# A change to a kernel

A Trainium2 kernel in raw Bass. Each change is traced through the code before it is run; then its result is given, and at the end why.

## The inputs

From the reference program:

~~~python
D_MODEL = 1024
BATCH = 1
SEQ = 512
DEPTH = 2
DEC_BATCH = 8
DEC_SEQ = 4
PAST_LEN = 2048
PAGE_SIZE = 128
N_EVEN = (DEPTH + 1) // 2
N_ODD = DEPTH // 2
CONV_K = 3
EPS = 1e-6
A_WIDTH = D_MODEL // 2
B_HEADS = 8
B_KV_HEADS = 2
B_GROUP = B_HEADS // B_KV_HEADS
B_HEAD_DIM = (D_MODEL // 2) // B_HEADS
WINDOW = 128
AB_SPLITS = [A_WIDTH, 2 * A_WIDTH, 3 * A_WIDTH, 3 * A_WIDTH + B_HEADS * B_HEAD_DIM,
             3 * A_WIDTH + (B_HEADS + B_KV_HEADS) * B_HEAD_DIM]
D_IN_AB = 3 * A_WIDTH + (B_HEADS + 2 * B_KV_HEADS) * B_HEAD_DIM
D_MIX_AB = A_WIDTH + B_HEADS * B_HEAD_DIM
C_HEADS = 8
C_DK = 128
C_DV = D_MODEL // C_HEADS
C_DK_T = C_HEADS * C_DK
C_DV_T = C_HEADS * C_DV
D_IN_C = 2 * C_DK_T + 2 * C_DV_T
HGRN_CHUNK = 64
D_FF = ((8 * D_MODEL // 3 + 255) // 256) * 256
kernel_name = 'hybrid_shortconv_swa_hgrn2_convffn_step'
_drawn_inputs = setup_inputs
def setup_inputs(seed: int = 0) -> dict:
    key = jax.random.key(seed)
    ks = jax.random.split(key, 24)
    f32 = jnp.float32
    def nrm(k, shape, scale=1.0):
        return scale * jax.random.normal(k, shape, f32)
    win_buf = min(WINDOW, PAST_LEN)
    return {
        'x_prompt': nrm(ks[0], (BATCH, SEQ, D_MODEL)),
        'x_sample': nrm(ks[1], (DEC_BATCH, DEC_SEQ, D_MODEL)),
        'state_conv_a': nrm(ks[2], (N_EVEN, DEC_BATCH, CONV_K - 1, A_WIDTH)),
        'cache_swa_k': nrm(ks[3], (N_EVEN, DEC_BATCH, win_buf, B_KV_HEADS, B_HEAD_DIM)),
        'cache_swa_v': nrm(ks[4], (N_EVEN, DEC_BATCH, win_buf, B_KV_HEADS, B_HEAD_DIM)),
        'state_hgrn': nrm(ks[5], (N_ODD, DEC_BATCH, C_HEADS, C_DK, C_DV), 0.3),
        'state_ffn_conv': nrm(ks[6], (DEPTH, DEC_BATCH, CONV_K - 1, D_FF), 0.5),
        'norm_mix_pre': 1.0 + nrm(ks[7], (DEPTH, D_MODEL), 0.02),
        'norm_mix_post': 1.0 + nrm(ks[8], (DEPTH, D_MODEL), 0.02),
        'norm_ffn_pre': 1.0 + nrm(ks[9], (DEPTH, D_MODEL), 0.02),
        'norm_ffn_post': 1.0 + nrm(ks[10], (DEPTH, D_MODEL), 0.02),
        'w_in_ab': nrm(ks[11], (N_EVEN, D_MODEL, D_IN_AB), D_MODEL ** -0.5),
        'conv_a_w': nrm(ks[12], (N_EVEN, CONV_K, A_WIDTH), CONV_K ** -0.5),
        'attn_sinks': nrm(ks[13], (N_EVEN, B_HEADS)),
        'w_out_ab': nrm(ks[14], (N_EVEN, D_MIX_AB, D_MODEL), D_MIX_AB ** -0.5),
        'w_in_c': nrm(ks[15], (N_ODD, D_MODEL, D_IN_C), D_MODEL ** -0.5),
        'hgrn_lb_logits': nrm(ks[16], (DEPTH, C_DK_T)),
        'hgrn_norm_g': 1.0 + nrm(ks[17], (N_ODD, C_DV), 0.02),
        'w_out_c': nrm(ks[18], (N_ODD, C_DV_T, D_MODEL), C_DV_T ** -0.5),
        'w_ffn_up': nrm(ks[19], (DEPTH, D_MODEL, 2 * D_FF), D_MODEL ** -0.5),
        'ffn_conv_w': nrm(ks[20], (DEPTH, CONV_K, D_FF), CONV_K ** -0.5),
        'w_ffn_down': nrm(ks[21], (DEPTH, D_FF, D_MODEL), D_FF ** -0.5),
    }
def setup_inputs(seed=0):
    import zlib
    import numpy as np
    out = dict(_drawn_inputs(seed))
    spreads = {}
    factors = {'norm_ffn_post': 2.914, 'hgrn_norm_g': 5.283}
    for name, (base, spread) in spreads.items():
        noise = np.random.default_rng([zlib.crc32(name.encode()), seed]).standard_normal(out[name].shape)
        drawn = base * np.exp(spread * noise) if base else spread * noise
        out[name] = __import__('jax').numpy.asarray(drawn.astype(out[name].dtype))
    for name, factor in factors.items():
        out[name] = (out[name] * factor).astype(out[name].dtype)
    return out
~~~

## The kernel

This version passes the check below. Parts that the changes do not touch are left out, as marked.

~~~python
from contextlib import ExitStack
import numpy as np
import concourse.bass as bass
from concourse import mybir
F32 = mybir.dt.float32
F32R = mybir.dt.float32r
I32 = mybir.dt.int32
ALU = mybir.AluOpType
ACT = mybir.ActivationFunctionType
AX_X = mybir.AxisListType.X
P = 128
D = 1024
TP, NB, TS = 512, 8, 4
# ... lines 14 to 27 left out
NCH = TP // CH
# ... lines 29 to 32 left out
PHASES = [("in_ab", 18, 8), ("out_ab", 8, 8), ("up0", 2 * KF, 8), ("down0", 2 * KD, KFH),
# ... lines 34 to 52 left out
def half_of(m):
    n, h = divmod(m, 2)
    kt = [k for name, u, k in PHASES if UNIT0[name] <= n < UNIT0[name] + u][0]
    first = (kt + 1) // 2
    return n, h, (0, first)[h], (first, kt - first)[h]
# ... lines 58 to 105 left out
def build(nc, dram):
# ... lines 107 to 113 left out
    with ctx:
        x = sb("x", [P, KD, T])
        rstd = sb("rstd", [P, T])
        S = [sb(f"scratch{i}", [P, T]) for i in range(4)]
# ... lines 118 to 134 left out
        with ExitStack() as at:
# ... lines 136 to 143 left out
            with ExitStack() as a:
# ... lines 145 to 170 left out
                with ExitStack() as b:
# ... lines 172 to 181 left out
                    kt = sb("kt", [P, NCH, P], F32, b)
                    kt_s = sb("kt_s", [3 * NB * TS, P], F32R, b)
# ... lines 184 to 195 left out
        A = [bank(f"aux{i}") for i in range(4)]
# ... lines 197 to 239 left out
        names = ("fl_ready", "sig_ready", "ff_ready", "lf_ready", "G_ready", "eG_ready", "qG_ready",
                 "kd_diff", "kd_exp", "kd_ready", "lev_diff", "lev_exp", "lev_ready", "diag_diff", "diag_exp",
                 "diag_ready", "al_done", "al_taken", "al_copied", "u_done", "us_done", "st_ready", "oc_done",
                 "osq_ready", "ostat_done", "ors_ready", "og_ready", "oy_ready", "oy_hi", "oy_lo",
                 "kdT_done", "kdT_hi", "kdT_copied", "v_hi", "v_lo", "vcT_done", "vcT_copied", "vbd_ready", "gn_ready",
                 "sg_ready", "gs_ready", "s0_scaled", "snew_ready", "lb_ready", "lb_done")
        C = {n: sem(n) for n in names}
# ... lines 247 to 260 left out
        R0, R1, R2 = [slice(i * NB * TS, (i + 1) * NB * TS) for i in range(3)]
# ... lines 262 to 317 left out
        def _(pe):
            def half(m, off, out, moving, kt_base, start, stop, tile_waits=None, ks=None, signal=1, ts=(0, 1), done=None):
                n, half_, _, kts = half_of(m + off if isinstance(off, int) else m)
                slot = slot_of(n) if isinstance(off, int) else n % 2
                if ks is None or 0 in ks:
                    pe.wait_ge(lo_ready, m + 1 + off)
                for k in ks or range(kts):
                    wc = slice(half_at(slot, half_) + k * P, half_at(slot, half_) + (k + 1) * P)
                    kk_ = kt_base + k
                    if tile_waits is not None:
# ... lines 328 to 335 left out
                if done is not None:
# ... lines 337 to 533 left out
                            half(2 * (UNIT0[name] + u) + e, 8 * i, u % 2, h, 4 * e, e == 0, e == 1)
                first_pair(name, norm)
                third_unit(name, norm // 2)
                half(2 * (UNIT0[name] + 2) + 1, 0, 0, h, 4, False, True)
                up(0, (3,))
                with pe.Fori(1, KF // 2) as i:
                    up(i, range(4))
                name = f"down{layer}"
                def down(i, peeled_first):
                    for tile in range(2):
                        pe.wait_ge(evac, TILE0[name] + tile - 1 + 2 * i)
                        if isinstance(i, int) and i == KD // 2 - 1 and tile == 1:
                            n = UNIT0[name] + 2 * KD - 2
                            last_tile([n, n + 1], (g_hi, g_lo), norm + 1)
                            continue
                        for r in range(2):
                            if peeled_first and tile == 0:
                                pe.wait_ge(g_ready, CA + KF * layer + (KFH, KF)[r])
                            for e in range(2):
                                half(2 * (UNIT0[name] + 2 * tile + r) + e, 8 * i, tile, (g_hi, g_lo),
                                     KFH * r + 6 * e, r == 0 and e == 0, r == 1 and e == 1)
                down(0, True)
                with pe.Fori(1, KD // 2 - 1) as i:
                    down(i, False)
                down(KD // 2 - 1, False)
                if layer == 1:
                    stats(norm + 1, 1)
            ffn(0)
            def levels(hd, which):
                b = (1, 2, 3, 0, 1)[which]
                lhs, rhs = (E2, E1) if which == 0 else (lev[which - 1], lev[which - 1])
                for c in range(NCH):
                    cs = slice(c * CH, (c + 1) * CH)
                    if which == 1:
                        mm = pe.matmul(A[b][64 * (c % 2):64 * (c % 2) + 64, 64 * (c // 2):64 * (c // 2) + 64],
                                       lhs[:, c * CH:c * CH + 64], lhs[:, c * CH + 64:(c + 1) * CH], start=True, stop=True)
                    elif which == 2:
                        for n in range(2):
                            at, col = 32 * (2 * n + c % 2), c * CH + 64 * n
                            mm = pe.matmul(A[b][at:at + 32, 32 * (c // 2):32 * (c // 2) + 32], lhs[:, col:col + 32],
                                           lhs[:, col + 32:col + 64], start=True, stop=True)
                    else:
                        for n in range(4):
                            rows, block = slice(32 * n, 32 * n + 32), slice(c * CH + 32 * n, c * CH + 32 * n + 32)
                            out, moving = A[b][rows, block], rhs[:, block]
                            if which:
                                out = A[b][rows, c * 64 + 16 * n:c * 64 + 16 * n + 16]
                                moving = later(moving, SPANS[which - 1])
                            mm = pe.matmul(out, lhs[:, block], moving, start=True, stop=True)
                mm.then_inc(C["al_done"], 1)
            def hgrn_tick(t, prev, cur):
                if prev is not None:
                    if t == 0:
                        pe.wait_ge(C["diag_ready"], 2 * prev + 2)
                        pe.wait_ge(C["kdT_copied"], prev + 1)
                        levels(prev, 0)
                        pe.wait_ge(C["v_hi"], prev + 1)
                        pe.matmul(A[3][0:NB * TS, 0:NB * TS], E2[:, TP:T], E1[:, TP:T], start=True, stop=True
                                  ).then_inc(C["al_done"], 1)
# ... lines 593 to 607 stand in the diff
                        pe.wait_ge(C["vbd_ready"], prev + 1)
                        for z in range(2):
                            pe.matmul(A[z][:, :], kt_s[:], vbd[:, 4 * z:4 * z + 4, :], start=True, stop=True
                                      ).then_inc(C["us_done"], 1)
                        pe.wait_ge(C["qG_ready"], prev + 1)
                        pe.wait_ge(state0_in, 16 * prev + 16)
                        for c in range(NCH):
                            cs = slice(c * CH, (c + 1) * CH)
                            mm = pe.matmul(A[3][:, cs], vt[:, c, :], AT[:, cs], start=True, stop=c == 0)
                            if c:
                                mm = pe.matmul(A[3][:, cs], Sst[:, c - 1, :], qG[:, cs], start=False, stop=True)
                        pe.matmul(A[2][:, 0:NB * TS], vt_s[:], AT_s[:], start=True, stop=False,
                                  skip_group_check=True)
                        for b in range(NB):
                            for i in range(4):
                                rows = slice(32 * i, 32 * i + 32)
                                mm = pe.matmul(A[2][rows, b * TS:(b + 1) * TS], S0[:, b, rows],
                                               qG[:, TP + b * TS:TP + (b + 1) * TS],
                                               start=False, stop=True, skip_group_check=True)
                        mm.then_inc(C["oc_done"], 1)
                    if t == 4:
                        pe.wait_ge(C["snew_ready"], 2 * prev + 2)
                        pe.wait_ge(C["osq_ready"], prev + 1)
                        pe.matmul(A[0][:, 0:H], ones[:], S[2][:, 0:H], start=True, stop=True)
# ... lines 632 to 638 stand in the diff
                        for c in range(NCH):
                            pe.transpose(A[0][:, c * P:(c + 1) * P], kd[:, c * CH:(c + 1) * CH], ident[:])
                        pe.transpose(A[1][0:NB * TS, 0:P], kd[:, TP:T], ident[:]).then_inc(C["kdT_done"], 1)
                    if t == 6:
                        pe.wait_ge(evac, tile("in_c", 2) + 4 * cur)
                        if prev is not None:
                            pe.wait_ge(C["og_ready"], prev + 1)
                        for c in range(NCH):
                            pe.transpose(A[3][:, c * P:(c + 1) * P], vv[:, c * CH:(c + 1) * CH], ident[:])
                        pe.transpose(A[2][0:NB * TS, 0:P], vv[:, TP:T], ident[:]).then_inc(C["vcT_done"], 1)
            def head(hd, prev, units):
                for u in units:
                    pe.wait_ge(evac, TILE0["in_c"] + u - 1 + 4 * hd)
                    for e in range(2):
                        if prev is None and (u, e) == (2, 0):
                            third_unit("in_c", 2)
                        else:
                            half(2 * (UNIT0["in_c"] + u) + e, 8 * hd, u % 2, h, 4 * e, e == 0, e == 1)
                        hgrn_tick(2 * u + e, prev, hd)
            first_pair("in_c", 4)
            head(0, None, (2, 3))
            with pe.Fori(1, HEADS) as hd:
                head(hd, hd - 1, range(4))
            def yc_ready(k):
                return (C["oy_lo"], k + 1)
            m = 2 * UNIT0["out_c"]
            for u in range(2):
                pe.wait_ge(evac, TILE0["out_c"] + u - 1)
                for e in range(2):
                    for t in ((0,), (1, 2), (3,), (4,))[2 * u + e]:
                        hgrn_tick(t, HEADS - 1, None)
                    half(m + 2 * u + e, 0, u, (y_hi, y_lo), 4 * e, e == 0, False, yc_ready if u == 0 else None,
                         ks=range(4 - e), signal=int(m + 2 * u + e == m))
            for u in range(2):
                half(m + 2 * u + 1, 0, u, (y_hi, y_lo), 4, False, True, yc_ready if u == 0 else None,
                     ks=[3], signal=1 + u)
            out_phase("out_c", (y_hi, y_lo), 5, None, first=2)
            ffn(1)
        @block.scalar
        def _(act):
            step = Steps(act_step)
            def split(m, off):
                s = m + off if isinstance(off, int) else m
                if s >= 2 * UNITS:
                    return
                n, h_, kt0, kts = half_of(s)
                if h_ == 0:
                    act.wait_ge(raw_ready[n % 4], 16 * ((m // 2) // 4 + 1) + (off * 2))
                slot = n % 2
                if isinstance(off, int):
                    slot = slot_of(n)
                    slot_free(n, h_, s)
                else:
                    act.wait_ge(half_done, m - 3 + off)
                cols, to = slice(kt0 * P, (kt0 + kts) * P), half_at(slot, h_)
                act.copy(w_hi[slot][:, to:to + kts * P], raw[n % 4][:, cols]).then_inc(hi_ready, 1)
            def slot_free(n, h_, s):
                for out, up in (("out_ab", "up0"), ("out_c", "up1")):
                    u = n - UNIT0[out]
# ... lines 698 to 723 left out
            def norm_root(norm, out, t):
# ... lines 725 to 727 left out
                step.mark(act.activation(out[:, cols(t)], src, ACT.Ln, bias=eps[:], scale=1.0 / (32 * D if pre else D)))
                step.wait(act)
                act.activation(out[:, cols(t)], out[:, cols(t)], ACT.Exp, scale=-0.5).then_inc(rstd_ready, 1)
            def sums_out(pre, t):
                act.wait_ge(sq_summed, 2 * pre - 1 + t)
                act.copy(S[2][:, cols(t)], A[2 + t][:, 0:H]).then_inc(sums_taken, 1)
# ... lines 734 to 762 left out
            def probs_copied(s):
                act.wait_ge(pT_done, s + 2)
                if s < 0:
                    act.copy(pT_s[:].rearrange("p a b -> p (a b)"), A[2][:, 0:2 * P]).then_inc(pT_copied, 1)
                    act.copy(pT_n[:].rearrange("p a b -> p (a b)"), A[3][0:TS, 0:2 * P]).then_inc(pT_copied, 1)
# ... lines 768 to 770 left out
                if s < 2:
                    act.copy(pT[:, 1, :], A[3][:]).then_inc(pT_copied, 2)
                    return
                for c in range(2):
                    act.copy(pT[:, c, :], A[2 + c][:]).then_inc(pT_copied, 1)
# ... lines 776 to 782 left out
            def attention_hi(s):
                act.wait_ge(o_done, s + 2)
                if s < 0:
                    for g in range(2):
# ... lines 787 to 789 left out
                        i_ = act.copy(dst, src.rearrange("p b (j t) -> p b j t", j=GRP))
# ... lines 791 to 793 left out
                act.copy(y_hi[:, 2 * pair:2 * pair + 2, n * WIN:(n + 1) * WIN],
# ... lines 795 to 802 left out
            def vT(part):
                act.wait_ge(vT_done, part + 1)
                if part == 0:
                    act.copy(vtok[:].rearrange("p a b -> p (a b)"), A[2][:]).then_inc(vT_copied, 1)
                else:
                    b = slice(4 * part - 4, 4 * part)
                    act.copy(vnew[:, b, :].rearrange("p a b -> p (a b)"), A[4 - part][0:TS, :]).then_inc(vT_copied, 1)
            for m in range(1, 36):
# ... lines 811 to 824 left out
                if m >= 12 and r == 5:
                    act.wait_ge(evac, tile("in_ab", 8 + 3 * c))
                    act.copy(y_hi[:, GRP + c, :], S[0][:]).then_inc(g_hi_ready, 1)
# ... lines 828 to 929 left out
            def ffn(layer):
                name = f"up{layer}"
                def up(i, s_off, first=False):
                    for u in range(2):
                        pair = CA + KF * layer + u + 2 * i
                        for t in range(4):
# ... lines 936 to 950 left out
                            if t == 3:
                                if first and u == 0:
                                    act.wait_ge(rescaled, RESCALED[name] + 2)
                                else:
                                    act.wait_ge(evac, tile(name, 2 * u + 1) + 4 * i)
                                act.copy(g_hi[:, u + 2 * i, :], S[3][:]).then_inc(g_hi_ready, 1)
                up(0, 0, True)
                act.preload_act_table_set("gelu_apprx_tanh_and_others")
                with act.Fori(1, KF // 2 - 1) as i:
                    up(i, 0)
                up(KF // 2 - 1, 8 * (KF // 2 - 1))
                name = f"down{layer}"
                def down(i, s_off):
                    for e in range(2):
                        if e == 1 and s_off > 0:
                            continue
                        for t in range(4):
                            split(2 * UNIT0[name] + 4 * e + t + 4 + s_off, 8 * i if s_off == 0 else 0)
                        if True:
                            out_tile(tile(name, e) + 2 * i, 3 + 4 * layer, 2 * i + e, e)
                with act.Fori(0, KD // 2 - 1) as i:
                    down(i, 0)
                act.preload_act_table_set("natural_log_exp_and_others")
                down(KD // 2 - 1, 8 * (KD // 2 - 1))
                if layer == 0:
                    after_down(3, gain_col(MIX_PRE, 1), "in_c")
                else:
                    after_down(7)
            ffn(0)
            STEPS_C = 7
            def hgrn_tick(t, prev, cur):
                if prev is not None:
                    if t == 0:
                        act.wait_ge(C["gn_ready"], prev + 1)
                        step.mark(act.activation(sg[:], sg[:], ACT.Exp, scale=-1.0))
                        step.wait(act)
                        step.mark(act.activation(sg[:], sg[:], ACT.Ln, bias=1.0))
                        step.wait(act)
                        act.activation(sg[:], sg[:], ACT.Exp, scale=-1.0).then_inc(C["sg_ready"], 1)
                    if t == 3:
                        act.wait_ge(C["oc_done"], prev + 1)
                        act.activation(S[2][:, 0:TP], A[3][:], ACT.Square)
                        act.activation(S[2][:, TP:T], A[2][:, 0:NB * TS], ACT.Square).then_inc(C["osq_ready"], 1)
                        if cur is not None:
                            act.wait_ge(C["s0_scaled"], prev + 1)
                            act.dma_start(S0[:], dram["state0"][cur, :, :, :]).then_inc(state0_in, 16)
                    if t == 4:
                        act.wait_ge(C["ostat_done"], prev + 1)
                        for z in range(2):
                            step.mark(act.activation(S[3][:, z * H:(z + 1) * H], A[z][:, 0:H], ACT.Ln, bias=eps[:],
                                                       scale=1.0 / P))
                        step.wait(act)
                        act.activation(S[3][:], S[3][:], ACT.Exp, scale=-0.5).then_inc(C["ors_ready"], 1)
                        act.wait_ge(C["snew_ready"], 2 * prev + 2)
                        act.dma_start(dram["o_ss"][prev, :, :, :], Snew[:]).then_inc(state_out, 16)
                        act.dma_start(dram["o_sp"][prev, :, :], Sst[:, NCH - 1, :]).then_inc(state_out, 16)
                if cur is not None:
                    if t == 1:
                        act.wait_ge(C["fl_ready"], cur + 1)
                        step.mark(act.activation(S[0][:], S[0][:], ACT.Exp, scale=-1.0))
                        step.wait(act)
# ... lines 1012 to 1018 stand in the diff
                    act.wait_ge(C["al_done"], 6 * prev + 3)
                    for z in range(2):
                        act.copy(pairs[0:64, z, :, 64:128], wide_[64 * z:64 * z + 64])
                    act.wait_ge(C["al_done"], 6 * prev + 4)
                    for n in range(2):
                        for z in range(2):
                            i_ = act.copy(pairs[64 * n:64 * n + 32, z, :, 64 * n + 32:64 * n + 64],
# ... lines 1026 to 1044 stand in the diff
                if cur is not None:
                    if t == 4:
                        act.wait_ge(C["diag_diff"], cur + 1)
                        act.activation(E1[:], E2[:], ACT.Exp)
                        act.activation(E2[:], E2[:], ACT.Exp, scale=-1.0).then_inc(C["diag_exp"], 1)
                    if 4 <= t <= 7:
                        l = t - 4
                        act.wait_ge(C["lev_diff"], 4 * cur + l + 1)
                        v = lev[l][:].rearrange("p (n a s) -> p n a s", a=2, s=SPANS[l])
                        act.activation(v[:, :, 0, :], v[:, :, 0, :], ACT.Exp, scale=-1.0)
                        act.activation(v[:, :, 1, :], v[:, :, 1, :], ACT.Exp).then_inc(C["lev_exp"], 1)
                    if t == 7:
                        act.wait_ge(state0_in, 16 * cur + 16)
                        act.wait_ge(C["eG_ready"], cur + 1)
                        if prev is not None:
                            act.wait_ge(state_out, 32 * prev + 32)
                        for b in range(NB):
                            last = TP + (b + 1) * TS - 1
# ... lines 1063 to 1068 stand in the diff
                        step.mark(act.copy(v_hi_s[:], A[2][R0, 0:P]))
                        step.wait(act)
                        act.copy(v3_s[R2, :], v_hi_s[:])
                        act.copy(v3_s[R0, :], v_hi_s[:]).then_inc(C["v_hi"], 1)
            def head(hd, prev, s_off):
                for t in range(8):
                    for q in halves_at(t, prev is None):
                        split(2 * UNIT0["in_c"] + q + s_off, 8 * hd if s_off == 0 else 0)
                    if isinstance(hd, int) and hd == 0 and t == 1:
                        norm_root(4, rstd, 1)
                    hgrn_tick(t, prev, hd)
            head(0, None, 0)
            base = step.n
            with act.Fori(1, HEADS - 1) as hd:
                step.n = base + STEPS_C * (hd - 1)
                head(hd, hd - 1, 0)
            step.n = base + STEPS_C * (HEADS - 2)
            head(HEADS - 1, HEADS - 2, 8 * (HEADS - 1))
            assert step.n == base + STEPS_C * (HEADS - 1), step.n - base
            for t in range(6):
                hgrn_tick(t, HEADS - 1, None)
            out_phase("out_c", 5)
            after_out("out_c", 5, gain_col(FFN_PRE, 1), "up1")
            ffn(1)
        @block.vector
        def _(dve):
            step = Steps(dve_step)
            def split(m, off):
                s = m + off if isinstance(off, int) else m
                if s >= 2 * UNITS:
                    return
                n, h_, kt0, kts = half_of(s)
                slot = slot_of(n) if isinstance(off, int) else n % 2
                dve.wait_ge(hi_ready, m + 1 + off)
                cols, to = slice(kt0 * P, (kt0 + kts) * P), slice(half_at(slot, h_), half_at(slot, h_) + kts * P)
                dve.tensor_tensor(w_lo[slot][:, to], raw[n % 4][:, cols], w_hi[slot][:, to], ALU.subtract
                                  ).then_inc(lo_ready, 1)
            def col(c, k):
                return vec[:, c + k:c + k + 1] if isinstance(k, int) else vec[:, bass.ds(k + c, 1)]
            def h_lo_tile(pre, k, c, t=0):
                dve.wait_ge(h_hi_ready, h_count(pre, t, k))
                q = cols(t) if pre else slice(0, T)
                dve.scalar_tensor_tensor(h_lo[:, k, q], x[:, k, q], col(c, k), h_hi[:, k, q], ALU.mult, ALU.subtract
                                         ).then_inc(h_ready, 1)
            def conv(src, w0, w1, count, sample_count):
                dve.wait_ge(tap_ready, count + 1)
                dve.wait_ge(sp_ready, sample_count + 1)
                y = S[1]
                ys = sample(y[:, TP:T])
                step.mark(dve.scalar_tensor_tensor(y[:, 1:TP], src[:, 0:TP - 1], w1, y[:, 1:TP], ALU.mult, ALU.add))
                step.mark(dve.scalar_tensor_tensor(ys, sp[:, :, 1:1 + TS], w1, ys, ALU.mult, ALU.add))
                step.wait(dve)
                dve.scalar_tensor_tensor(y[:, 2:TP], src[:, 0:TP - 2], w0, y[:, 2:TP], ALU.mult, ALU.add)
                dve.scalar_tensor_tensor(ys, sp[:, :, 0:TS], w0, ys, ALU.mult, ALU.add).then_inc(conv_done, 1)
            dve.wait_ge(vec_in, 16)
            for k in range(KD):
                h_lo_tile(0, k, gain_col(MIX_PRE, 0))
                if k < 2:
                    split(2 * k, 0)
# ... lines 1128 to 1409 left out
            def level_q(l, cur):
                dve.wait_ge(C["lev_exp"], 4 * cur + l + 1)
                v, q = [z.rearrange("p (n a s) -> p n a s", a=2, s=SPANS[l]) for z in (lev[l][:], qn[:, 0:TP])]
                dve.tensor_tensor(v[:, :, 1, :], v[:, :, 1, :], q[:, :, 1, :], ALU.mult).then_inc(C["lev_ready"], 1)
# ... lines 1414 to 1432 left out
                gs_ = sample(G[:, TP:T])
                g8 = G[:, 0:TP].rearrange("p (c s) -> p c s", s=8)
                dve.tensor_tensor(E2[:, 0:TP].rearrange("p (c s) -> p c s", s=8), g8,
                                  g8[:, :, 3:4].broadcast_to([P, TP // 8, 8]), ALU.subtract)
                dve.tensor_tensor(sample(E2[:, TP:T]), gs_, gs_[:, :, 1:2].broadcast_to([P, NB, TS]),
                                  ALU.subtract).then_inc(C["diag_diff"], 1)
            def kdT_lo(cur):
                dve.wait_ge(C["kdT_hi"], cur + 1)
                dve.tensor_tensor(kt_s[R2, :], A[1][R0, 0:P], kt_s[R0, :], ALU.subtract).then_inc(C["kdT_copied"], 1)
            def came(b, which):
                dve.tensor_copy(arrival[0:NB * TS, which:which + 1], A[b][0:NB * TS, 0:1])
            def take_level(prev, which):
                b = (1, None, None, 0, 1)[which]
                order = (0, None, None, 2, 3)[which]
                dve.wait_ge(C["al_done"], 6 * prev + which + 1 + (which > 0))
                if order:
                    dve.wait_ge(C["al_copied"], prev + 1)
                    dve.wait_ge(C["al_taken"], 4 * prev + order)
                came(b, which)
                if which == 0:
                    at, al = [z[:].rearrange("p (c t) -> p c t", c=NCH) for z in (AT, A[b])]
                    mask = masks[:, 0:1, :].broadcast_to([P, NCH, CH])
                else:
                    span = SPANS[which - 1]
                    n = CH // (2 * span)
                    at = later(AT[:], span).rearrange("p (c n) s -> p c n s", c=NCH)
                    al = A[b][:, 0:TP // 2].rearrange("p (c n s) -> p c n s", c=NCH, s=span)
                    mask = later(masks[:, which, :], span).rearrange("p (c n) s -> p c n s", c=1)
                    mask = mask.broadcast_to([P, NCH, n, span])
                dve.copy_predicated(at, mask, al).then_inc(C["al_taken"], 1)
            def head_out(t, cur):
                u = t // 2
                out = (S[0], qn, vv, gn)[u]
                if isinstance(cur, int) and cur == 0 and t == 1:
                    first_pair("in_c", (S[0][:], qn[:]))
                    dve.wait_ge(rstd_ready, 10)
                    dve.tensor_tensor(S[0][:], S[0][:], rstd[:], ALU.mult).then_inc(rescaled, 1)
                    dve.wait_ge(rescaled, RESCALED["in_c"] + 1)
                else:
                    dve.wait_ge(half_done, 2 * UNIT0["in_c"] + t + 1 + 8 * cur)
                    dve.tensor_tensor(tok2(out[:]), acc_v[u % 2], tok2(rstd[:]), ALU.mult).then_inc(evac, 1)
                if t == 1:
                    dve.wait_ge(evac, tile("in_c", 0) + 4 * cur)
                    dve.tensor_scalar(S[0][:], S[0][:], -80.0, None, ALU.max).then_inc(C["fl_ready"], 1)
                    if isinstance(cur, int) and cur == 0:
                        dve.tensor_tensor(qn[:], qn[:], rstd[:], ALU.mult).then_inc(rescaled, 1)
                        dve.wait_ge(rescaled, RESCALED["in_c"] + 2)
                if t == 7:
                    dve.wait_ge(evac, tile("in_c", 3) + 4 * cur)
                    dve.tensor_scalar(sg[:], gn[:], -80.0, None, ALU.max).then_inc(C["gn_ready"], 1)
            def hgrn_tick(t, prev, cur):
                if prev is not None:
                    if t == 0:
                        take_level(prev, 0)
                        dve.wait_ge(C["al_done"], 6 * prev + 2)
                        came(3, 5)
                        dve.copy_predicated(AT_s[:], mask_s[:], A[3][0:NB * TS, 0:NB * TS]).then_inc(C["al_taken"], 1)
                        states(prev)
                    if t == 1:
# ... lines 1492 to 1498 stand in the diff
                        dve.wait_ge(C["osq_ready"], prev + 1)
                        dve.wait_ge(C["gs_ready"], prev + 1)
                        dve.scalar_tensor_tensor(sg[:, 0:TP], A[3][:], vec[:, V_NG:V_NG + 1], sg[:, 0:TP],
                                                 ALU.mult, ALU.mult)
                        dve.scalar_tensor_tensor(sg[:, TP:T], A[2][:, 0:NB * TS], vec[:, V_NG:V_NG + 1],
                                                 sg[:, TP:T], ALU.mult, ALU.mult).then_inc(C["og_ready"], 1)
                    if t == 5:
                        dve.wait_ge(C["ors_ready"], prev + 1)
                        dve.wait_ge(C["og_ready"], prev + 1)
# ... lines 1508 to 1514 stand in the diff
                if prev is not None and t == 3:
                    if cur is not None:
                        kd_ops(cur)
                    dve.wait_ge(C["s0_scaled"], prev + 1)
                    for z in range(2):
                        dve.wait_ge(C["us_done"], 2 * prev + 1 + z)
                        half_b = slice(4 * z, 4 * z + 4)
                        dve.tensor_tensor(Snew[:, half_b, :], Snew[:, half_b, :],
                                          A[z][:].rearrange("p (a b) -> p a b", a=4), ALU.add).then_inc(C["snew_ready"], 1)
                    if cur is not None:
                        diag_ops(cur)
                if cur is None:
                    return
                if t == 2:
                    dve.wait_ge(C["sig_ready"], cur + 1)
                    one_lb = lb[:, 7, cur:cur + 1] if isinstance(cur, int) else lb[:, 7, bass.ds(cur, 1)]
                    low = lb[:, 6, cur:cur + 1] if isinstance(cur, int) else lb[:, 6, bass.ds(cur, 1)]
                    dve.scalar_tensor_tensor(kk[:], S[0][:], one_lb, S[1][:], ALU.mult, ALU.mult)
                    step.mark(dve.tensor_scalar(S[1][:], S[1][:], one_lb, low, ALU.mult, ALU.add))
                    step.wait(dve)
                    dve.tensor_scalar(S[1][:], S[1][:], F_FLOOR, None, ALU.max).then_inc(C["ff_ready"], 1)
# ... lines 1536 to 1541 stand in the diff
                    kd_ops(cur)
                    diag_ops(cur)
                if t == 4:
                    level_ops(0, cur)
                    level_ops(1, cur)
# ... lines 1547 to 1560 stand in the diff
                    level_q(2, cur)
                    level_q(3, cur)
            def head(hd, prev, s_off):
                for t in range(8):
                    first = prev is None and t < 4
                    if t % 2 and not (first and t == 3):
                        head_out(t, hd)
                    if t == 7 and prev is not None:
                        dve.wait_ge(state_out, 32 * prev + 32)
                    for q in halves_at(t, prev is None):
                        if not (first and t == 1):
                            split(2 * UNIT0["in_c"] + q + s_off, 8 * hd if s_off == 0 else 0)
                    hgrn_tick(t, prev, hd)
            head(0, None, 0)
            base, STEPS_C = step.n, 4
            with dve.Fori(1, HEADS - 1) as hd:
                step.n = base + STEPS_C * (hd - 1)
                head(hd, hd - 1, 0)
            step.n = base + STEPS_C * (HEADS - 2)
            head(HEADS - 1, HEADS - 2, 8 * (HEADS - 1))
            assert step.n == base + STEPS_C * (HEADS - 1), step.n - base
            for t in range(6):
                hgrn_tick(t, HEADS - 1, None)
            out_phase("out_c", 3)
            after_out("out_c", 5, 1, "up1")
            ffn(1)
        @block.gpsimd
        def _(pool):
            pool.memset(ones[:], 1.0).then_inc(set_up, 1)
            pool.memset(eps[:], EPS).then_inc(set_up, 1)
            pool.memset(qbd[:], 0.0).then_inc(set_up, 1)
            step = Steps(pool_step)
            def add_squares(norm):
                i = (norm + 1) // 2
                if norm:
                    pool.wait_ge(stat_done, 2 * norm)
                pool.wait_ge(sq_ready, SQ0[i] + 2)
                pool.tensor_tensor(S[2][:], S[0][:], S[1][:], ALU.add).then_inc(sq_added, 2)
                for t in range(2 if norm % 4 == 1 else 1):
                    q = cols(t) if norm % 4 == 1 else slice(0, T)
                    for k in range(2, KD - 1):
                        pool.wait_ge(sq_ready, SQ0[i] + 1 + k + (KD - 3) * t)
                        pool.wait_ge(sq_added, AD0[i] + k + (KD - 3) * t)
                        pool.tensor_tensor(S[2][:, q], S[2][:, q], S[k % 2][:, q], ALU.add).then_inc(sq_added, 1)
            def conv_side(src, state, tail, count, input_out, ready=evac):
                pool.wait_ge(ready, input_out)
                if not isinstance(count, int) or count:
                    pool.wait_ge(conv_done, count)
                step.mark(pool.tensor_copy(sp[:, :, 0:2], state()))
                step.mark(pool.tensor_copy(sp[:, :, 2:2 + TS], sample(src[:, TP:T])))
                step.wait(pool)
                step.mark(pool.tensor_copy(tail(), src[:, TP - 2:TP]))
                pool.tensor_copy(state(), sp[:, :, TS:TS + 2]).then_inc(sp_ready, 1)
            add_squares(0)
            pool.wait_ge(const_in, 48)
            pool.wait_ge(evac, tile("in_ab", 3))
            pool.wait_ge(rescaled, 2)
            pool.wait_ge(set_up, 3)
            for g in range(2):
# ... lines 1620 to 1664 left out
            def hgrn(prev, cur):
                if prev is not None:
                    pool.wait_ge(C["sg_ready"], prev + 1)
                    pool.tensor_tensor(sg[:], sg[:], gn[:], ALU.mult).then_inc(C["gs_ready"], 1)
                if cur is not None:
                    pool.wait_ge(C["kd_exp"], cur + 1)
                    pool.tensor_tensor(kd[:], kd[:], kk[:], ALU.mult).then_inc(C["kd_ready"], 1)
                if cur is not None:
                    if prev is None:
# ... lines 1674 to 1677 left out
                    for l in range(4):
                        key_level(l, cur)
                        if l == 0:
                            if prev is not None:
# ... lines 1682 to 1684 left out
            def key_level(l, cur):
                pool.wait_ge(C["lev_exp"], 4 * cur + l + 1)
                v, k_ = [z.rearrange("p (n a s) -> p n a s", a=2, s=SPANS[l]) for z in (lev[l][:], kk[:, 0:TP])]
                pool.tensor_tensor(v[:, :, 0, :], v[:, :, 0, :], k_[:, :, 0, :], ALU.mult).then_inc(C["lev_ready"], 1)
# ... lines 1689 to 1702 left out
def _layouts(a):
    f = {k: np.asarray(v) for k, v in a.items()}
    xt = np.concatenate([f["x_prompt"][0], f["x_sample"].reshape(NB * TS, D)], 0).T
    def units(w, cols, kt=8):
        out = []
        for r0, c in cols:
            blk = w[r0:r0 + kt * P, c] if isinstance(c, np.ndarray) else w[r0:r0 + kt * P, c:c + P]
            out.append(blk.reshape(kt, P, P).transpose(1, 0, 2).reshape(P, kt * P))
# ... lines 1711 to 1768 left out
~~~

## The check

Each version is built for the chip and then run in the instruction-level simulator with its race detector on. The run must end, and the outputs must be finite and agree with the reference within bounds. A version can fail by a data race, a semaphore race, a deadlock, NaN or inf, wrong values, a read of memory that it has not written, or a refusal by the build. The simulator fills memory that was never written with NaN and refuses most reads of bytes that still belong to an earlier tile.

## Change 1, to the kernel above

~~~diff
--- before.py
+++ after.py
@@ -593,15 +593,12 @@
                         for c in range(NCH):
                             mm = pe.matmul(A[0][:, c * P:(c + 1) * P], kt[:, c, :], vt[:, c, :], start=True, stop=True)
                         mm.then_inc(C["u_done"], 1)
-                    if t == 1:
+                    if t == 2:
                         pe.wait_ge(C["lev_ready"], 8 * prev + 8)
                         pe.wait_ge(C["al_taken"], 4 * prev + 2)
-                        levels(prev, 1)
-                        levels(prev, 2)
-                    if t == 2:
                         pe.wait_ge(C["st_ready"], prev + 1)
-                        levels(prev, 3)
-                        levels(prev, 4)
+                        for which in range(1, 5):
+                            levels(prev, which)
                     if t == 3:
                         pe.wait_ge(C["al_copied"], prev + 1)
                         pe.wait_ge(C["al_taken"], 4 * prev + 4)
@@ -632,7 +629,7 @@
                         pe.matmul(A[1][:, 0:H], ones[:], S[2][:, H:T], start=True, stop=True
                                   ).then_inc(C["ostat_done"], 1)
                 if cur is not None:
-                    if t == (6 if prev is None else 5):
+                    if t == 6:
                         pe.wait_ge(C["kd_ready"], cur + 1)
                         if prev is not None:
                             pe.wait_ge(C["ors_ready"], prev + 1)
@@ -1012,7 +1009,11 @@
                         step.mark(act.activation(S[1][:], S[0][:], ACT.Ln, bias=1.0))
                         step.wait(act)
                         act.activation(S[1][:], S[1][:], ACT.Exp, scale=-1.0).then_inc(C["sig_ready"], 1)
-                if prev is not None and t == 1:
+                if cur is not None:
+                    if t == 2:
+                        act.wait_ge(C["ff_ready"], cur + 1)
+                        act.activation(S[1][:], S[1][:], ACT.Ln).then_inc(C["lf_ready"], 1)
+                if prev is not None and t == 2:
                     wide_, narrow = [z[:, 0:s].rearrange("p (c s) -> p c s", c=2) for z, s in ((A[2], 128), (A[3], 64))]
                     pairs = AT[:].rearrange("p (c r t) -> p r c t", c=2, r=2)
                     act.wait_ge(C["al_taken"], 4 * prev + 2)
@@ -1026,19 +1027,11 @@
                                           narrow[32 * (2 * n + z):32 * (2 * n + z) + 32])
                     i_.then_inc(C["al_copied"], 1)
                 if cur is not None:
-                    if t == 2:
-                        act.wait_ge(C["ff_ready"], cur + 1)
-                        act.activation(S[1][:], S[1][:], ACT.Ln).then_inc(C["lf_ready"], 1)
                     if t == 3:
                         act.wait_ge(C["G_ready"], cur + 1)
                         act.activation(eG[:], G[:], ACT.Exp).then_inc(C["eG_ready"], 1)
                         act.wait_ge(C["kd_diff"], cur + 1)
                         act.activation(kd[:], kd[:], ACT.Exp).then_inc(C["kd_exp"], 1)
-                    if t == 5:
-                        act.wait_ge(C["kdT_done"], cur + 1)
-                        act.copy(kt[:].rearrange("p a b -> p (a b)"), A[0][:])
-                        act.copy(kt_s[R1, :], A[1][R0, 0:P])
-                        act.copy(kt_s[R0, :], A[1][R0, 0:P]).then_inc(C["kdT_hi"], 1)
                 if prev is not None and t == 5:
                     act.wait_ge(C["oy_ready"], prev + 1)
                     act.copy(y_hi[:, prev, :], S[3][:]).then_inc(C["oy_hi"], 1)
@@ -1063,6 +1056,10 @@
                             i_ = act.activation(Snew[:, b, :], S0[:, b, :], ACT.Copy, scale=eG[:, last:last + 1])
                         i_.then_inc(C["s0_scaled"], 1)
                     if t == 6:
+                        act.wait_ge(C["kdT_done"], cur + 1)
+                        act.copy(kt[:].rearrange("p a b -> p (a b)"), A[0][:])
+                        act.copy(kt_s[R1, :], A[1][R0, 0:P])
+                        act.copy(kt_s[R0, :], A[1][R0, 0:P]).then_inc(C["kdT_hi"], 1)
                         act.wait_ge(C["vcT_done"], cur + 1)
                         act.copy(vt[:].rearrange("p a b -> p (a b)"), A[3][:])
                         act.copy(vt_s[:], A[2][R0, 0:P]).then_inc(C["vcT_copied"], 1)
@@ -1492,7 +1489,7 @@
                         dve.wait_ge(C["v_lo"], prev + 1)
                         v3 = v3_s[:].rearrange("p (a b) -> p a b", a=1).broadcast_to([3 * NB * TS, NB, P])
                         dve.tensor_tensor(vbd[:], v3, own[:], ALU.mult).then_inc(C["vbd_ready"], 1)
-                    if t == 2:
+                    if t == 2 and cur is None:
                         take_level(prev, 3)
                         take_level(prev, 4)
                     if t == 4:
@@ -1508,7 +1505,6 @@
                         dve.tensor_tensor(S[3][:], S[3][:], sg[:], ALU.mult).then_inc(C["oy_ready"], 1)
                         if cur is not None:
                             level_ops(2, cur)
-                            kdT_lo(cur)
                         dve.wait_ge(C["oy_hi"], prev + 1)
                         dve.tensor_tensor(y_lo[:, prev, :], S[3][:], y_hi[:, prev, :], ALU.subtract
                                           ).then_inc(C["oy_lo"], 1)
@@ -1536,6 +1532,9 @@
                     if prev is None:
                         dve.wait_ge(const_c, 64)
                         dve.wait_ge(set_up, 5)
+                    else:
+                        take_level(prev, 3)
+                        take_level(prev, 4)
                     dve.wait_ge(C["lf_ready"], cur + 1)
                     dve.tensor_tensor_scan(G[:], keep[:], S[1][:], 0.0, ALU.mult, ALU.add).then_inc(C["G_ready"], 1)
                 if prev is None and t == 3:
@@ -1547,14 +1546,13 @@
                 if t == 5:
                     if prev is None:
                         level_ops(2, cur)
-                    if prev is None:
-                        kdT_lo(cur)
                     level_q(0, cur)
                     dve.wait_ge(C["diag_exp"], cur + 1)
                     dve.tensor_tensor(E2[:], E2[:], kk[:], ALU.mult).then_inc(C["diag_ready"], 1)
                 if t == 6:
                     level_ops(3, cur)
                     level_q(1, cur)
+                    kdT_lo(cur)
                     dve.wait_ge(C["v_hi"], cur + 1)
                     dve.tensor_tensor(v3_s[R1, :], vt_s[:], v_hi_s[:], ALU.subtract).then_inc(C["v_lo"], 1)
                 if t == 7:
~~~

### Trace

1. Hunks in order.
- PE ticks: `levels(prev, 1)` and `levels(prev, 2)` move to `t == 2`, so all four levels stand there behind `lev_ready`, `al_taken` 4·prev+2 and `st_ready`. Banks are A[2], A[3], A[0], A[1]. Tick 1 becomes empty.
- PE: the kd transposes into A[0]/A[1] go from tick 5 (with prev) to tick 6.
- ACT: the `lf_ready` block moves ahead of the AT copies; those copies go from tick 1 to tick 2.
- ACT: the `kdT_done` block (kt, kt_s R1/R0, `kdT_hi`) goes from tick 5 to the start of the `if t == 6` block.
- DVE: `take_level(prev, 3/4)` stay early at tick 2 only when `cur is None`.
- DVE: `kdT_lo` leaves tick 5 in both its places.
- DVE: with prev and cur, `take_level` 3 and 4 run after `ff_ready` and before `lf_ready`.
- DVE: `kdT_lo(cur)` runs at tick 6 before the `v_hi` wait.

2. Counts of `al_done` and `al_taken`. Per head, `al_done` gets level 0 (+1), the AT_s product (+1) and levels 1 to 4 (+4), which is 6. ACT waits 6·prev+3 for level 1 and +4 for level 2. `take_level` waits `6 * prev + which + 1 + (which > 0)`: +5 for level 3 and +6 for level 4. `al_taken` gets level 0, AT_s, 3 and 4, which is 4. For prev=0 the thresholds are 3, 4, 5, 6; for prev=3 they are 21 to 24; for prev=7 they are 45 to 48. No increment changed its order on PE or DVE, so no threshold can be met by a different increment.

3. Is each take run exactly once? With prev None, tick 2 takes the `prev is None` branch and has no take. With both present, the guard `t == 2 and cur is None` is false and the `else` branch runs. With cur None, the early guard runs, then `if cur is None: return`. The total is one take each per head, giving 4·prev+4 for the PE wait at tick 3.

4. Do the engines wait in a circle at tick 2 with both heads present? DVE: `sig_ready` comes from ACT tick 1, then DVE gives `ff_ready`. ACT tick 2 waits `ff_ready`, gives `lf_ready`, then waits `al_taken` 4·prev+2 (DVE tick 0) and `al_done`. PE tick 2 waits `lev_ready` 8·prev+8 (DVE and Pool work of the previous head) and `st_ready` (the prev-only work of DVE tick 0, `states(prev)`). PE then raises `al_done` to +6, ACT raises `al_copied`, DVE takes 3 and 4 and meets the `lf_ready` already given. Had ACT kept the copies first, `lf_ready` would still follow; either order has no cycle.

5. Can the weight pipeline close a cycle, now that ACT blocks at tick 2 on PE tick 2, which follows PE's half q=2? `halves_at` is left out. ACT and DVE both call their splits through `halves_at(t, prev is None)` before `hgrn_tick(t, ...)`. Before the change DVE already blocked at its tick 2 on PE's level 3 at tick 2, with exactly the splits through tick 2 issued, and each DVE split needs the same ACT split. The ACT splits issued by tick 2 are therefore sufficient. PE's `evac` wait at u=1 concerns tiles no later than unit 0 of this head, which `head_out(1)` gives at DVE tick 1.

6. Last head, cur None. PE runs ticks `(1, 2)` together after the first half of out_c. ACT tick 1 now does nothing for it; ACT tick 2 copies. DVE tick 1 gives `vbd_ready`, then tick 2 takes 3 and 4 after `al_copied`. The old copies depended on the same PE position, between those two halves, so no additional half stands in front.

7. Bank hazards at PE tick 2. A[2] last held the v transpose; ACT's readers end at `v_hi`, on which PE waits at tick 0. A[3] last held the AT_s product, covered by `al_taken` 4·prev+2. A[0] held the u product, covered by `st_ready`. A[1] held level 0, covered by `al_taken`. While ACT reads A[2] PE may write A[3], A[0] or A[1]; ACT reads A[3] only after level 2 is done. DVE reads A[0] after level 3 is done while PE may write A[1]. The skill's PSUM page makes two engines in one bank and quadrant the hazard; these are different banks. At tick 3 PE waits `al_copied` and `al_taken` 4·prev+4 before it writes any of the four again.

8. AT in SBUF. ACT writes its off-diagonal blocks after `al_taken` 4·prev+2, so after the level 0 predicated copy. DVE level 3 waits `al_copied` and `al_taken` 4·prev+2; level 4 waits 4·prev+3. PE reads AT after both semaphores. Ordered throughout.

9. lev[0] and lev[1] are now read one tick later. Who overwrites them? `level_ops(0, cur)` and `level_ops(1, cur)` run at DVE tick 4, and `level_ops` 2 and 3 at ticks 5 and 6. DVE at tick 2 has already waited `al_done` 6·prev+6. ACT and Pool touch lev only after `lev_diff` and `lev_exp`. The readers are finished in time.

10. kd transposes at PE tick 6. `kd_ready` and, with prev, `ors_ready` still stand ahead; the latter follows ACT's reads of A[0]/A[1], since `step.wait(act)` covers both Ln. Nothing on PE at tick 5 uses those banks. kd is next rewritten by `kd_ops` at the next head's tick 3, after DVE passed `kdT_hi`, itself after `kdT_done`.

11. Does the removed tick 5 wait leave something open? ACT tick 5 now waits `oy_ready` and writes y_hi; tick 5 and 6 level exponentials wait on their own `lev_diff`. DVE tick 5 runs `level_ops(2)` and waits `oy_hi`; none reads kt or kt_s. kt's old readers on PE are tick 0, and kt_s's are tick 3, both ahead of the transpose that gives `kdT_done` (PE matmuls complete in program order).

12. Tick 6 across engines: PE gives `kdT_done`, then needs `evac` of tile 2 (DVE tick 5) and `og_ready` (DVE tick 4). ACT copies kt, gives `kdT_hi`, then waits `vcT_done`, and ends at `v_hi`. DVE does `level_ops(3)`, `level_q(1)`, then waits `kdT_hi`, `v_hi`. `level_q(1)` needs `lev_exp` 4·cur+2 from ACT tick 5. No wait points backwards. DVE reads A[1] only after ACT's copies from A[1], while ACT moves to A[3]/A[2]. The next tick 0 waits `kdT_copied` before level 0 overwrites A[1] and before kt is used.

13. Marks: the moved ACT blocks contain no `step.mark`, so `STEPS_C = 7` holds; DVE's moved calls add none, and its 4 holds. No operand shape or dtype changes, so the build has nothing new to refuse.

14. Weighing. Values are the same computations in a different schedule. The riskiest new access is ACT's tick 2 copy of A[2]/A[3] into AT behind `ff_ready`, closed by the `al_done` and `al_taken` waits and by DVE's `al_copied` wait. The left-out `halves_at` and `level_ops` leave slight doubt. The forecast is that the version passes.

Verdict before the run: it passes the check (chance of passing: 91 in 100).

### Result

The version failed with a data race.

~~~text
RaceCondition: Single-core race (core 0)
WRITE(c_kk) without proper synchronization with prior op READ(c_kk) which is Pool instruction #174, but this WRITE is only synchronized with Pool instructions through #173.
Prior Instruction I-9834 :  PL TensorTensor wait:S[lev_exp]>=1 out=[dt.float32@lev0_set:[[512, 128], [128, 4], [1, 64]]] in=[dt.float32@lev0_set:[[512, 128], [128, 4], [1, 64]], dt.float32@c_kk_set:[[544, 128], [128, 4], [1, 64]]] op=AluOpType.mult  update:S[lev_ready]++1
Current Instruction I-8868 : DVE TensorScalarPtr out=[dt.float32@c_kk_set:[[544, 128], [1, 544]]] in=[dt.float32@scratch0_set:[[544, 128], [1, 544]], dt.float32@lb_set:R[DVE_tmp_8873][[64, 128], [1, 1]], dt.float32@scratch1_set:[[544, 128], [1, 544]]] op0=AluOpType.mult reverse0=False op1=AluOpType.mult reverse1=False apply_transpose=False is_tensor_scalar_addr=False is_scalar_tensor_tensor=True is_tensor_tensor_scan=False negate_second_output=False 
~~~

## Trying a fix

The message's prior instruction is Pool #174, I-9834: `key_level(0, 0)` multiplies `lev[0]` by `kk`. The current one, I-8868, is DVE's write of `kk[:]` at tick 2 with `prev` 0 and `cur` 1, ordered only after Pool #173. Formerly `take_level(prev, 3)` stood ahead of that write: its wait for `al_done` 6·prev+5 followed PE's wait for `lev_ready` 8·prev+8, hence all four `key_level` reads. The new guard `if t == 2 and cur is None:` and the `else` branch put the takes behind the write, and `sig_ready` implies nothing about Pool. A repair must order the write after all eight `lev_ready` increments of the previous head. Moving the takes back would deadlock: they wait for `al_copied`, which ACT now gives only after `ff_ready`. A DVE wait directly before the `kk` write suffices.

~~~diff
--- before.py
+++ after.py
@@ -1523,4 +1523,6 @@
                     return
                 if t == 2:
+                    if prev is not None:
+                        dve.wait_ge(C["lev_ready"], 8 * prev + 8)
                     dve.wait_ge(C["sig_ready"], cur + 1)
                     one_lb = lb[:, 7, cur:cur + 1] if isinstance(cur, int) else lb[:, 7, bass.ds(cur, 1)]
~~~

Each head adds four `level_q` and four `key_level` increments, so 8·prev+8 covers every Pool read of the old `kk`. The next head's increments need its `lev_diff`, given by DVE after this wait, so the count stays unambiguous. The needed Pool work depends on ACT's tick 7 of the previous head, which gives no visible circle. A further ordering once carried by the early takes, or a wait in Pool's left-out lines, is the remaining risk, judged small. Chance of passing: 88 in 100.

The patched version passed the check.

The pass bears out the missing order on `kk`; the patched version was not run on a chip. The patch cures the fault. It also holds `ff_ready` behind the level products of the previous head, as the early takes did before the change. "A repair must order the write after all eight `lev_ready` increments" is stricter than the fault: only Pool's four `key_level` reads of `kk` lacked the order. The four `level_q` increments are DVE's own and read `qn`; the wait includes them because they share the semaphore. "`sig_ready` implies nothing about Pool" is false: ACT's earlier wait for `kdT_done` carries `kd_ready`, though no `key_level`. That `level_ops` gives `lev_diff` rests on left-out lines.

## Why change 1 failed

Before the change the reads of `kk` were protected at third hand: `lev_ready` to PE, PE's `al_done` to DVE's early takes. The wait now names `lev_ready`, the semaphore that Pool's `key_level` raises.

The deciding rule is the message's: the write needs a synchronisation with the earlier read. The Trainium skill's architecture overview calls unsynchronised access by two engines a real hazard, so a chip could multiply by the next head's keys. Whether the timing would hit is not run.

The trace in hindsight. Step 4 passed over the place: "`sig_ready` comes from ACT tick 1, then DVE gives `ff_ready`." The sentence is true, and so is its finding that no wait closes a circle, but it treated the DVE stretch between those two semaphores as a link in a deadlock check and never listed its writes. The first of them is `kk`.

Step 3 counted the takes once each but not the waits that moved with them. Step 9 asked the right question for `lev` only, whose rewrite comes at tick 4; `kk` is rewritten at tick 2, before the `al_done` waits of the moved takes. No step visited `kk`.

The printed `key_level` reads `kk[:, 0:TP]` and increments `lev_ready`. Following that semaphore to its waiters in the printed code of the failing version leads to PE alone, and from PE to DVE first through the moved `take_level`. Step 14's ranking of the AT copy as the riskiest access, and its pass, fall with this. The `al_done` and `al_taken` counts of step 2 recount correctly.

To carry over. When a call containing waits is moved later on an engine, list each read and write it moves behind and find what now orders that access after other engines' conflicting accesses, including those once covered only through a third engine.
